# A change to a kernel

A Trainium2 kernel in raw Bass. Each change is traced through the code before it is run; then its result is given, and at the end why.

## The inputs

From the reference program:

~~~python
D_MODEL = 1024
BATCH = 1
SEQ = 512
DEPTH = 2
DEC_BATCH = 8
DEC_SEQ = 4
PAST_LEN = 2048
PAGE_SIZE = 128
N_MIXERS = 2
N_LRU_LAYERS = (DEPTH + 1) // 2
N_SWA_LAYERS = DEPTH // 2
D_RNN = D_MODEL
LRU_BLOCKS = 8
LRU_BLOCK = D_RNN // LRU_BLOCKS
CONV_W = 4
LRU_C = 8.0
N_HEADS = 16
HEAD_DIM = 64
N_KV_HEADS = 2
GROUP = N_HEADS // N_KV_HEADS
WINDOW = 128
BLK = WINDOW
QKV_DIM = (N_HEADS + 2 * N_KV_HEADS) * HEAD_DIM
D_FF = 4 * D_MODEL
ALPHA = (2.0 * DEPTH) ** 0.25
BETA = (8.0 * DEPTH) ** -0.25
LN_EPS = 1e-5
kernel_name = 'hybrid_rglru_swa_sink_decoder_step'
~~~

The reference program's inputs, by name, type and shape:

~~~text
x_prompt: float32 [1, 512, 1024]
x_sample: float32 [8, 4, 1024]
state_lru_h: float32 [1, 8, 1024]
state_lru_conv: float32 [1, 8, 3, 1024]
cache_swa_k: float32 [1, 8, 128, 2, 64]
cache_swa_v: float32 [1, 8, 128, 2, 64]
lru_w_x: float32 [1, 1024, 1024]
lru_b_x: float32 [1, 1024]
lru_w_y: float32 [1, 1024, 1024]
lru_b_y: float32 [1, 1024]
lru_conv_w: float32 [1, 4, 1024]
lru_conv_b: float32 [1, 1024]
lru_w_ga: float32 [1, 8, 128, 128]
lru_b_ga: float32 [1, 8, 128]
lru_w_gi: float32 [1, 8, 128, 128]
lru_b_gi: float32 [1, 8, 128]
lru_lam: float32 [1, 1024]
lru_w_out: float32 [1, 1024, 1024]
lru_b_out: float32 [1, 1024]
swa_w_qkv: float32 [1, 1024, 1280]
swa_b_qkv: float32 [1, 1280]
swa_sinks: float32 [1, 16]
swa_w_o: float32 [1, 1024, 1024]
swa_b_o: float32 [1, 1024]
mlp_w_up: float32 [2, 1024, 4096]
mlp_w_down: float32 [2, 4096, 1024]
ln1_g: float32 [2, 1024]
ln1_b: float32 [2, 1024]
ln2_g: float32 [2, 1024]
ln2_b: float32 [2, 1024]
~~~

## The kernel

This version passes the check below. Parts that the changes do not touch are left out, as marked.

~~~python
import numpy as np
import concourse.bass as bass
from concourse import mybir
from contextlib import ExitStack
F32 = mybir.dt.float32
F32R = mybir.dt.float32r
ALU = mybir.AluOpType
ACT = mybir.ActivationFunctionType
AX = mybir.AxisListType
D = 1024
SEQ, DEC_B, DEC_T = 512, 8, 4
NS = DEC_B * DEC_T
TOK = SEQ + NS
KT = D // 128
DFF = 4 * D
CHUNKS = DFF // 512
# ... lines 17 to 21 left out
EPS = 1e-5
NEG = -1.0e30
HALF = [(0, 256), (256, TOK - 256)]
HW = TOK - 256
# ... lines 26 to 36 left out
def tile_pos(L, h, m):
    return 16 * L + 8 * h + m
# ... lines 39 to 43 left out
BANKS = 8
def build(nc, xp_t, xs_t, vec, w_y, w_x, w_ga, w_gi, w_out, w_qkv, w_o, w_up, w_down,
          ck_t, cache_k, cache_v, y_t, small, k_p, v_p, k_s, v_s):
    ctx = ExitStack()
    with ctx:
        top = [nc.sbuf_base]
        def place(name, shape, dt, at=None):
            size = int(np.prod(shape[1:])) * 4
            if at is None:
                at = (top[0] + 31) // 32 * 32
                top[0] = at + size
            t = nc.alloc_sbuf_tensor_at(name, shape, dt, offset=at)
            t_at[name] = at
            return t
        t_at = {}
# ... lines 59 to 65 left out
        acc = place("acc", [128, KT, TOK], F32)
# ... lines 67 to 72 left out
        ones = place("ones", [128, 128], F32)
# ... lines 74 to 84 left out
        sums = [[place("sum_a", [128, HW], F32, t_at["z"]), place("sumsq_a", [128, HW], F32, t_at["z"] + 4 * HW)],
                [place("sum_b", [128, HW], F32), place("sumsq_b", [128, HW], F32)]]
        sqt = place("sqt", [128, 2, HW], F32, t_at["sq"])
# ... lines 88 to 102 left out
        m_half = 4 * TOK * 4
# ... lines 104 to 112 left out
        v_t = place("v_t", [128, TOK], F32, t_at["m_lo"] + m_half)
        k_t = place("k_t", [128, TOK], F32, t_at["m_lo"] + m_half + 4 * TOK)
        v_tok = place("v_tok", [128, NB, 128], F32, t_at["m_lo"] + m_half + 8 * TOK)
        k_tok = place("k_tok", [128, 128], F32, t_at["m_lo"] + m_half + 8 * TOK + 2048)
        kv_new = place("kv_new", [NS, 2, 128], F32, t_at["m_lo"] + m_half + 8 * TOK + 2560)
        q_a = place("q_a", [128, 4, SEQ], F32, t_at["m_hi"])
        q_b = place("q_b", [128, 4, SEQ], F32, t_at["m_lo"])
        probs = place("probs", [128, PROBS, 4, 256], F32, t_at["sq"])
        sqt_late = place("sqt_late", [128, 2, HW], F32, t_at["z"] + 8 * HW)
# ... lines 122 to 127 stand in the diff
            return (q_a if i < 4 else q_b)[:, i % 4, :]
        bank = ctx.enter_context(nc.psum_tensor("bank", [128, BANKS, 512], F32))
        def sem(name):
            return ctx.enter_context(nc.semaphore(name))
        s_vec = sem("vec_loaded")
        s_xa = [sem(f"x_half_a_loaded_{k}") for k in range(4)]
        s_xb = sem("x_half_b_loaded")
        s_arrived = [sem(f"slab_arrived_{i}") for i in range(STAGES)]
        s_whi, s_wlo = sem("slab_hi_done"), sem("slab_lo_done")
        s_unit = sem("unit_done")
        s_evA, s_evV = sem("read_by_scalar"), sem("read_by_vector")
        s_xhi, s_xlo, s_res0 = sem("x_hi_done"), sem("x_lo_done"), sem("residual_ready")
        s_const = sem("constants_ready")
        s_sp, s_spe = sem("softplus_in"), sem("softplus_exp")
        s_dv = sem("derived_ready")
        s_halo, s_conv = sem("halo_ready"), sem("conv_done")
        s_xchi, s_xclo = sem("xc_hi_done"), sem("xc_lo_done")
        s_root, s_gated = sem("root_ready"), sem("gated_ready")
        s_scan, s_p = sem("scan_done"), sem("product_ready")
        s_phi, s_plo = sem("product_hi_done"), sem("product_lo_done")
        s_gelu = sem("last_gelu_done")
        s_sqt, s_s1, s_s2 = sem("square_ready"), sem("sum_added"), sem("square_added")
        s_var, s_std = sem("variance_ready"), sem("deviation_ready")
        s_xhat, s_y, s_ylo, s_res = sem("normed"), sem("y_ready"), sem("y_lo_done"), sem("residual_done")
        s_yout = [sem("y_out_even"), sem("y_out_odd")]
        s_hhi, s_hsq, s_hlo = sem("hidden_hi"), sem("hidden_sq"), sem("hidden_lo")
        s_tsum = sem("weight_sum_ready")
        s_ssum = sem("token_sum_ready")
        s_scaled = sem("residual_scaled")
        s_shi, s_slo = sem("token_sum_hi_done"), sem("token_sum_lo_done")
        s_cache = sem("cache_loaded")
        s_tok = sem("token_major_transposed")
        s_tokc = sem("token_major_copied")
        s_sc, s_sm, s_max = sem("scores_done"), sem("scores_masked"), sem("max_ready")
        s_exp, s_den, s_nrm = sem("exp_done"), sem("denominators_ready"), sem("probs_normed")
# ... lines 163 to 168 stand in the diff
        def psum(l, c, p, t):
            n = chunk_unit(l, c, {P1: 6, P6: 6, P7: 6, P4: 6, P5: 4, P3: 4, P2: 2}[p])
            return bank[:, (n + t) % BANKS, :]
        def V(name, a=0, n=1):
            at = VEC[name][0]
            return vecs[:, at + a:at + a + n]
        reader = []
        mark = {}
        special = {}
        def plan(name, who, banks=()):
            mark[name] = len(reader)
            for k, b in enumerate(banks):
                special[len(reader) + k] = b
            reader.extend(who)
        def bank_of(n):
            return special[n] if n in special else n % BANKS
        def used_before(n):
            return max(k for k in range(n) if bank_of(k) == bank_of(n))
        for s in range(8):
            plan(("x", s), "AA")
            if s:
                plan(("gate", s - 1), "AAAA")
            plan(("y", s), "AA")
        plan(("gate", 7), "AAAA")
        def ahead(L):
            return 2 if L == 0 else 1
        def plan_tiles(name, L, banks=()):
            plan((name, L, 0), "V" * 8, banks)
            plan((name, L, 1, 0), "V" * ahead(L))
            plan(("ln", L, 0), "AV")
            plan((name, L, 1, 1), "V" * (8 - ahead(L)))
        def plan_mlp(l):
            plan(("ln", 2 * l, 1), "AV")
            plan(("first", l), "A" * 4 + "V" * 8 + "A" * 4 + "V" * 8)
            plan(("loop", l), ("AA-VAAAA-V-V---A" + "V" * 16) * (CHUNKS - 2))
            plan(("last", l), "A" * 4 + "V" * 8 + "A")
            plan(("ln", 2 * l + 1, 0), "AV")
            plan(("last_rest", l), "A" * 3 + "V" * 8)
        def chunk_unit(l, c, at):
# ... lines 208 to 211 left out
            return mark[("last", l)] + at if at < 13 else mark[("last_rest", l)] + at - 13
# ... lines 213 to 221 left out
        def unit_of(name, L, h, m):
            if name == "down":
                return down_unit(L // 2, CHUNKS - 1, h, m)
            if h == 0:
                return mark[(name, L, 0)] + m
            return mark[(name, L, 1, 0)] + m if m < ahead(L) else mark[(name, L, 1, 1)] + m - ahead(L)
        plan_tiles("o", 0)
        plan_mlp(0)
        plan(("ln", 1, 1), "AV")
        plan(("qkv", 0, 0), "AAAA")
        plan(("qkv", 1, 0), "AAAA")
        ab = [(mark[("qkv", 0, 0)] + k) % BANKS for k in range(BANKS)]
        PV, FILL, SCORE, TRANS = (ab[0], ab[3]), ab[1:3], ab[4:6], ab[6:8]
        plan(("qkv", 0, 1), "AAAA", ab[0:4])
        plan(("qkv", 1, 1), "AA", FILL[0:2])
        plan(("qkv", 2, 0), "AA", (PV[1], PV[1]))
        plan(("qkv", 1, 1, 2), "AA", FILL[0:2])
        plan(("qkv", 2, 1), "AA", FILL[0:2])
        def qkv_unit(g, h, t):
# ... lines 241 to 247 stand in the diff
        uv = [w_up[l].rearrange("(k p) c -> p k c", p=128) for l in range(2)]
        dwv = [w_down[l].rearrange("(k p) c -> p k c", p=128) for l in range(2)]
        def quad(view, g, j):
            return view[:, 2 * j:2 * j + 2, 512 * g:512 * g + 512]
        job_at = {}
        jobs = []
# ... lines 254 to 357 left out
        def _(sp):
            def put(st, src):
# ... lines 360 to 363 left out
                sp.dma_start(dst, src).then_inc(s_arrived[st], 16)
            def load(j, src):
                if emptied[j] is not None:
                    sp.wait_ge(s_wlo, emptied[j] + 1)
# ... lines 368 to 374 left out
            def load_down(l, c, i=0):
                for k, emptier in enumerate((T2, T3, T4, B22)):
                    sp.wait_ge(s_wlo, i * SPLITS + (split_no(l, c, emptier) + 1))
                    if k == 0:
                        sp.wait_ge(s_tsum, i * 4 + 4 * ((CHUNKS - 2) * l + c))
                    row = slice(4 * c + k, 4 * c + k + 1) if isinstance(i, int) else bass.ds(i * 4 + (4 * c + k), 1)
                    put(where[split_no(l, c, DOWN[k])][0], dwv[l][:, row, :])
            def load_blocks(l, c, i=0, freed=None):
                for b in range(4):
                    sp.wait_ge(s_wlo, i * SPLITS + freed[b])
# ... lines 385 to 404 left out
            def load_x(k):
                sp.dma_start(acc[:, 2 * k:2 * k + 2, 0:256],
# ... lines 407 to 415 left out
            for p in range(4):
                if p == 0:
                    sp.dma_start(acc[:, :, 256:512],
                                 xp_t[:, 256:512].rearrange("(k p) t -> p k t", p=128)).then_inc(s_xb, 16)
                    sp.dma_start(acc[:, :, 512:TOK], xs_t.rearrange("(k p) t -> p k t", p=128)).then_inc(s_xb, 16)
# ... lines 421 to 424 left out
                sp.wait_ge(s_wlo, emptied[j] + 1)
                st = where[j][0]
                dst = stage[:, st, 0:512].rearrange("p (b g c) -> p b g c", b=2, g=2)
                for n, w in enumerate((w_ga, w_gi)):
                    sp.dma_start(dst[:, :, n, :], w[2 * p:2 * p + 2].rearrange("b i j -> i b j"))\
# ... lines 430 to 437 left out
            sp.wait_ge(s_tokc, 3)
            sp.dma_start(k_p, k_tok[:, :]).then_inc(s_kv_kept, 16)
            sp.dma_start(v_p, v_tok[:, NB - 1, :]).then_inc(s_kv_kept, 16)
            for n, dst in ((0, k_s), (1, v_s)):
                for b in range(DEC_B):
                    sp.dma_start(dst[b, WIN - DEC_T:WIN, :], kv_new[DEC_T * b:DEC_T * b + DEC_T, n, :])\
# ... lines 444 to 454 stand in the diff
        def split_targets(j):
            kind, w = jobs[j]
            st = where[j][0]
            if kind == "g":
                p = (j - 4) // 5
                return gate_hi[:, p % 2, :], gate_lo[:, p % 2, :], stage[:, st, 0:512]
# ... lines 461 to 464 left out
        def _(act):
            A = nc.scalar.activation
            seq = [0]
            def ordered(ins):
                seq[0] += 1
                ins.then_inc(s_seqA, 1)
                return seq[0]
# ... lines 472 to 490 left out
            def unit(n):
                act.wait_ge(s_unit, n + 1)
                return bank[:, bank_of(n), :]
# ... lines 494 to 512 left out
            def chain_gates(s):
# ... lines 514 to 523 left out
                act.wait_ge(s_evA, read_by(m0 + 4, "A"))
            def chain_decay(s):
                p, (_, n) = s // 2, HALF[s % 2]
                for t in range(2):
                    m = 2 * p + t
                    last = ordered(A(decay[:, t, :n], th_r[:, t, :n], ACT.Exp, bias=dv[:, 2, m:m + 1],
                                     scale=dv[:, 2, m:m + 1]))
                act.wait_ge(s_seqA, last)
                for t in range(2):
                    m = 2 * p + t
                    last = ordered(A(th_r[:, t, :n], th_r[:, t, :n], ACT.Tanh, bias=dv[:, 3, m:m + 1],
                                     scale=dv[:, 3, m:m + 1]))
                return last
            def chain_root(s, last):
                _, n = HALF[s % 2]
                act.wait_ge(s_seqA, last)
                A(th_r[:, :, :n], th_r[:, :, :n], ACT.Sqrt).then_inc(s_root, 1)
# ... lines 541 to 544 left out
            def copy_u(s, t):
# ... lines 546 to 551 left out
                A(u[:, t, 3:3 + 256], src[:, 0:256], ACT.Identity, bias=V("b_x", 2 * p + t)).then_inc(s_evA, 1)
            def gelu(s, t):
                p, (_, n) = s // 2, HALF[s % 2]
                A(z[:, s % 2, t, :n], unit(mark[("y", s)] + t)[:, :n], ACT.Gelu_apprx_tanh,
                  bias=V("b_y", 2 * p + t)).then_inc(s_evA, 1)
# ... lines 557 to 559 left out
            for s in range(8):
                h, (_, n) = s % 2, HALF[s % 2]
                act.wait_ge(s_halo, s + 1)
                if s == 0:
                    act.wait_ge(s_sp, 1)
                    A(tiny[:, 2, :], tiny[:, 1, :], ACT.Exp, scale=-1.0).then_inc(s_spe, 1)
# ... lines 566 to 577 left out
                if s >= 1:
                    chain_gates(s - 1)
                    last = chain_decay(s - 1)
# ... lines 581 to 606 left out
            last = chain_decay(7)
            def square(L, h, m):
                c0, n = HALF[h]
                pos = tile_pos(L, h, m)
                act.wait_ge(s_evV, read_by(unit_of("down" if L % 2 else "o", L, h, m) + 1, "V"))
                if pos >= 2:
                    act.wait_ge(s_s2, pos - 1)
                A((sqt_late if L == 2 else sqt)[:, pos % 2, :n], acc[:, m, c0:c0 + n], ACT.Square).then_inc(s_sqt, 1)
# ... lines 615 to 617 left out
            act.wait_ge(s_evA, read_by(mark[("y", 7)] + 2, "A"))
# ... lines 619 to 622 left out
            def norm_stats(L, h):
                _, n = HALF[h]
                m0 = mark[("ln", L, h)]
                idx = 2 * L + h
                if idx:
                    act.wait_ge(s_xhat, 4 * idx)
                A(mean[:, :n], unit(m0)[:, :n], ACT.Copy).then_inc(s_evA, 1)
                act.wait_ge(s_var, idx + 1)
                A(rstd[:, :n], msq[:, :n], ACT.Sqrt).then_inc(s_std, 1)
            def norm_apply(L, h, beside=lambda t: None):
                c0, n = HALF[h]
                idx = 2 * L + h
                for k in range(KT):
                    act.wait_ge(s_xhat, 4 * idx + k // 2 + 1)
                    g, b = V("ln_g", L * KT + k), V("ln_b", L * KT + k)
                    xhat = acc[:, k, c0:c0 + n]
                    if L < 3:
                        A(x_hi[:, k, c0:c0 + n], xhat, ACT.Identity, bias=b, scale=g)
                        A(xhat, xhat, ACT.Identity, bias=b, scale=g).then_inc(s_y, 1)
                    elif k % 2 == 0:
                        A(xhat, xhat, ACT.Identity, bias=b, scale=g).then_inc(s_yout[0], 1)
                    if k % 2:
                        beside(k // 2)
# ... lines 646 to 662 left out
            def up(l, q, c=0, i=0):
# ... lines 664 to 668 left out
                A(relu[:, q % 2, :n], bank[:, n0 % BANKS, :n], ACT.Relu).then_inc(s_evA, 1)
                act.wait_ge(s_evA, i * 8 + read_by(n0 + 1, "A"))
                A(m_hi[:, q % 4, c0:c0 + n], relu[:, q % 2, :n], ACT.Square).then_inc(s_hhi, 1)
# ... lines 672 to 682 left out
            def chunk(l, c, i=0):
# ... lines 684 to 704 left out
                A(h21[:, :, :], bank[:, b0:b0 + 2, 0:HW], ACT.Relu).then_inc(s_evA, 1)
# ... lines 706 to 712 left out
            def scale_residual(l, h):
# ... lines 714 to 718 left out
                for t in range(4):
                    a = acc[:, 2 * t:2 * t + 2, c0:c0 + n]
                    A(a, a, ACT.Copy, scale=ALPHA).then_inc(s_scaled, 1)
# ... lines 722 to 804 left out
            def take_transposes(o):
# ... lines 806 to 809 left out
                if step_width(TILES[o]) > WIN:
                    ordered(ins)
                    rows = NS if TILES[o] == 16 else 128
                    ins = A(probs_t[0:rows, o % 2, 1, :], bank[0:rows, TRANS[1], :], ACT.Copy)
# ... lines 814 to 831 left out
            A(v_tok[:, :, :], bank[:, FILL[0], :].rearrange("p (n d) -> p n d", n=NB), ACT.Copy).then_inc(s_tokc, 1)
            act.wait_ge(s_tok, 2)
            A(k_tok[:, :], bank[:, FILL[1], 0:128], ACT.Copy).then_inc(s_tokc, 1)
            A(kv_new[:, :, :], bank[0:NS, FILL[1], 128:384].rearrange("p (n d) -> p n d", n=2), ACT.Copy)\
# ... lines 836 to 838 left out
            for o in range(2, 17):
# ... lines 840 to 848 left out
                if o == DEC:
                    act.wait_ge(s_rows, 1)
                    A(rows16[:, :, :, :], bank[:, PV[o % 2], 0:256].rearrange("p (v b d) -> p v b d", v=2, b=2),
                      ACT.Copy).then_inc(s_rowsc, 1)
                for v in mixed_now(o):
                    take_mixed(v)
                if late_now(o) is not None:
# ... lines 856 to 863 stand in the diff
            seq = [0]
            def ordered(ins):
                seq[0] += 1
                ins.then_inc(s_seqV, 1)
                dve.wait_ge(s_seqV, seq[0])
            def split(js):
                for j in js:
                    hi, lo, raw = split_targets(j)
                    dve.wait_ge(s_whi, j + 1)
                    vt.tensor_tensor(lo, raw, hi.bitcast(F32), ALU.subtract).then_inc(s_wlo, 1)
            def split_in(l, c, k, i=0):
# ... lines 875 to 877 left out
                vt.tensor_tensor(lo, raw, hi.bitcast(F32), ALU.subtract).then_inc(s_wlo, 1)
            def weight_sum(l, c, k, i=0):
# ... lines 880 to 893 left out
                vt.tensor_tensor(dst, a, b, ALU.subtract).then_inc(s_tsum, 1)
            def halves(k):
                return x_hi[:, k:k + 4, 0:256].bitcast(F32), x_lo[:, k:k + 4, 0:256].bitcast(F32)
            def token_sums_12(l):
                hi, lo = halves(0)
                dve.wait_ge(s_y, 8 * (4 * l + 1) + 8)
                vt.tensor_tensor(raw_a[:, :, :], acc[:, 0:4, 256:TOK], acc[:, 4:8, 256:TOK], ALU.add).then_inc(s_ssum, 1)
                dve.wait_ge(s_ssum, 4 * l + 1)
                seq[0] += 1
                vt.tensor_copy(raw_b[:, :, 256:HW], raw_a[:, :, 256:HW]).then_inc(s_seqV, 1)
                ordered(vt.tensor_tensor(raw_b[:, :, 0:256], raw_a[:, :, 0:256], hi, ALU.subtract))
                vt.tensor_tensor(raw_b[:, :, 0:256], raw_b[:, :, 0:256], lo, ALU.subtract).then_inc(s_ssum, 1)
            def token_sum_3(l, part):
                hi, lo = halves(0)
                if part == 0:
                    dve.wait_ge(s_slo, 4 * l + 1)
                    seq[0] += 2
                    vt.tensor_copy(raw_a[:, :, 256:HW], acc[:, 0:4, 512:TOK]).then_inc(s_seqV, 1)
                    vt.tensor_tensor(raw_a[:, :, 0:256], acc[:, 0:4, 256:512], hi, ALU.subtract).then_inc(s_seqV, 1)
                else:
                    dve.wait_ge(s_seqV, seq[0])
                    vt.tensor_tensor(raw_a[:, :, 0:256], raw_a[:, :, 0:256], lo, ALU.subtract).then_inc(s_ssum, 1)
            def token_sum_4(l):
# ... lines 917 to 919 left out
                vt.tensor_tensor(raw_b[:, :, 0:256], raw_b[:, :, 0:256], lo, ALU.add).then_inc(s_ssum, 1)
            def token_lo(l, n, lo, hi, raw):
                dve.wait_ge(s_shi, 4 * l + n)
                vt.tensor_tensor(lo, raw, hi.bitcast(F32), ALU.subtract).then_inc(s_slo, 1)
# ... lines 924 to 926 left out
            def x_split(h, ks=range(4)):
                c0, n = HALF[h]
                for k in ks:
                    dve.wait_ge(s_xhi, 4 * h + k + 1)
                    vt.tensor_tensor(x_lo[:, 2 * k:2 * k + 2, c0:c0 + n], acc[:, 2 * k:2 * k + 2, c0:c0 + n],
                                     x_hi[:, 2 * k:2 * k + 2, c0:c0 + n].bitcast(F32), ALU.subtract).then_inc(s_xlo, 1)
            vt.memset(ones[:, :], 1.0 / D).then_inc(s_const, 1)
# ... lines 934 to 957 left out
            def derive():
# ... lines 959 to 965 left out
                vt.tensor_scalar(dv[:, 2, :], f, -4.0, None, ALU.mult).then_inc(s_dv, 1)
            def halo(s):
# ... lines 968 to 972 left out
                else:
                    at = VEC["conv_state"][0] + 2 * p * DEC_B * 3
                    state = vecs[:, at:at + 2 * DEC_B * 3].rearrange("p (t b k) -> p t b k", t=2, b=DEC_B)
                    for t in range(2):
                        seq[0] += 1
                        vt.tensor_copy(us[:, t, :, 0:3], state[:, t]).then_inc(s_seqV, 1)
                    vt.tensor_copy(u[:, :, 0:3], u[:, :, 256:259]).then_inc(s_halo, 1)
            def gated(s):
                _, n = HALF[s % 2]
                dve.wait_ge(s_evA, read_by(mark[("gate", s)] + 4, "A"))
                vt.scalar_tensor_tensor(th_g[:, :, :n], th_g[:, :, :n], 1.0, xc[s % 2][:, :, :n], ALU.add, ALU.mult)\
                    .then_inc(s_gated, 1)
            def recur(s):
# ... lines 986 to 1007 left out
                for t in range(2):
                    m = 2 * p + t
                    seq[0] += 1
                    vt.tensor_copy(out_small[:, m, 0:1], th_r[:, t, 255:256]).then_inc(s_seqV, 1)
                    if h == 1:
                        seq[0] += 1
                        vt.tensor_copy(out_small[:, m, 1:9], th_r[:, t, 256 + DEC_T - 1:n:DEC_T]).then_inc(s_seqV, 1)
                if s < 7:
                    dve.wait_ge(s_evA, read_by(mark[("y", s)] + 2, "A"))
                else:
                    dve.wait_ge(s_gelu, 1)
                vt.tensor_tensor(z[:, s % 2, :, :n], th_r[:, :, :n], z[:, s % 2, :, :n], ALU.mult).then_inc(s_p, 1)
# ... lines 1020 to 1023 left out
            for s in range(8):
# ... lines 1025 to 1031 left out
                dve.wait_ge(s_evA, read_by(mark[("x", s)] + 2, "A"))
                if s >= 2:
                    dve.wait_ge(s_xclo, s - 1)
                for k in range(CONV):
                    for t in range(2):
# ... lines 1037 to 1039 left out
                        if k == 0:
                            ins = vt.tensor_scalar(xp, u[:, t, 0:256], wk, V("conv_b", m), ALU.mult, ALU.add)
                        else:
                            ins = vt.scalar_tensor_tensor(xp, u[:, t, k:k + 256], wk, xp, ALU.mult, ALU.add)
                        if h == 1:
                            seq[0] += 1
                            ins.then_inc(s_seqV, 1)
                            xs = xcs[:, t, 256:n].rearrange("p (b t) -> p b t", t=DEC_T)
                            if k == 0:
                                ins = vt.tensor_scalar(xs, us[:, t, :, 0:DEC_T], wk, V("conv_b", m), ALU.mult, ALU.add)
                            else:
                                ins = vt.scalar_tensor_tensor(xs, us[:, t, :, k:k + DEC_T], wk, xs, ALU.mult, ALU.add)
                        if k == CONV - 1 and t == 1:
                            ins.then_inc(s_conv, 1)
                        else:
                            seq[0] += 1
                            ins.then_inc(s_seqV, 1)
                    if k < CONV - 1:
                        dve.wait_ge(s_seqV, seq[0])
                if h == 1:
                    for t in range(2):
                        m = 2 * p + t
                        rows = out_small[:, m, 9:36].rearrange("p (b k) -> p b k", k=3)
                        seq[0] += 2
                        vt.tensor_copy(rows[:, 0, :], u[:, t, 256:259]).then_inc(s_seqV, 1)
                        vt.tensor_copy(rows[:, 1:9, :], us[:, t, :, DEC_T:DEC_T + 3]).then_inc(s_seqV, 1)
# ... lines 1066 to 1075 left out
                        split(next_jobs(s)[1:2])
                    recur(s - 1)
                split(next_jobs(s)[1 + h if s < 7 else 1:])
            def tile_done(L, h, m, src, n_read):
                c0, n = HALF[h]
                if n_read > 8:
                    dve.wait_ge(s_evV, n_read - 8)
# ... lines 1083 to 1088 stand in the diff
                s1 = sums[h][0]
                if m == 0:
                    vt.tensor_copy(s1[:, :n], acc[:, m, c0:c0 + n]).then_inc(s_s1, 1)
                else:
                    vt.tensor_tensor(s1[:, :n], acc[:, m, c0:c0 + n], s1[:, :n], ALU.add).then_inc(s_s1, 1)
            def norm_stats(L, h):
                _, n = HALF[h]
                m0 = mark[("ln", L, h)]
                idx = 2 * L + h
                dve.wait_ge(s_evA, read_by(m0 + 1, "A"))
                ordered(vt.tensor_tensor(msq[:, :n], mean[:, :n], mean[:, :n], ALU.mult))
                vt.tensor_tensor(msq[:, :n], unit(m0 + 1)[:, :n], msq[:, :n], ALU.subtract).then_inc(s_evV, 1)
                dve.wait_ge(s_evV, read_by(m0 + 2, "V"))
                vt.tensor_scalar(msq[:, :n], msq[:, :n], 0.0, EPS, ALU.max, ALU.add).then_inc(s_var, 1)
            def norm_apply(L, h, after_low=lambda t: None, after_mult=lambda t: None, after_centre=lambda: None,
                           after_root=lambda: None):
                c0, n = HALF[h]
                idx = 2 * L + h
                def pair(a, t):
                    return a[:, 2 * t:2 * t + 2, c0:c0 + n]
                def wide(a):
                    return a[:, 0:n].rearrange("p (o n) -> p o n", o=1).broadcast_to([128, 2, n])
                def low(t):
                    if L == 3:
                        return
                    dve.wait_ge(s_y, 8 * idx + 2 * t + 2)
                    vt.tensor_tensor(pair(x_lo, t), pair(acc, t), pair(x_hi, t).bitcast(F32), ALU.subtract)\
                        .then_inc(s_ylo, 2)
                for t in range(4):
                    seq[0] += 1
                    vt.tensor_tensor(pair(acc, t), pair(acc, t), wide(mean), ALU.subtract).then_inc(s_seqV, 1)
                after_centre()
                dve.wait_ge(s_std, idx + 1)
                ordered(vt.reciprocal(rstd[:, :n], rstd[:, :n]))
                after_root()
                for t in range(4):
                    vt.tensor_tensor(pair(acc, t), pair(acc, t), wide(rstd), ALU.mult).then_inc(s_xhat, 1)
                    after_mult(t)
                for t in range(4):
                    low(t)
                    after_low(t)
            def add_tile(name, L, h, m):
                n0 = unit_of(name, L, h, m)
                tile_done(L, h, m, unit(n0), read_by(n0 + 1, "V"))
# ... lines 1133 to 1148 left out
            def up(l, q, c=0, i=0):
# ... lines 1150 to 1152 left out
                dve.wait_ge(s_evA, i * 8 + read_by(n0 + 1, "A"))
# ... lines 1154 to 1158 left out
                vt.tensor_tensor(m_lo[:, q % 4, c0:c0 + n], h_sq[:, q % 2, :n],
                                 m_hi[:, q % 4, c0:c0 + n].bitcast(F32), ALU.subtract).then_inc(s_hlo, 1)
            def accumulate(l, c, h, m, i=0):
# ... lines 1162 to 1165 left out
                dve.wait_ge(s_evV, i * 19 + (read_by(n0, "V") - 8))
                if c == 0:
                    dve.wait_ge(s_scaled, 8 * l + 4 * h + m // 2 + 1)
                vt.tensor_tensor(a, bank[:, n0 % BANKS, :n], a, ALU.add).then_inc(s_evV, 1)
            def accumulate_pair(l, h, m):
# ... lines 1171 to 1176 left out
                vt.tensor_tensor(a, bank[:, b0:b0 + 2, :n], a, ALU.add).then_inc(s_evV, 2)
            def combine(l, c, i, at, p, kept, kept_at):
                n0 = chunk_unit(l, c, at)
                dve.wait_ge(s_unit, i * 32 + (n0 + 1))
                dve.wait_ge(s_evA, i * 7 + read_by(chunk_unit(l, c, kept_at + 2), "A"))
                w = kept.shape[2]
                vt.tensor_tensor(kept, both(l, c, p)[:, :, 0:w], kept, ALU.add).then_inc(s_evV, 1)
# ... lines 1184 to 1186 left out
            def relu_sq(l, c, i, kept, at):
                dve.wait_ge(s_evV, i * 19 + read_by(chunk_unit(l, c, at) + 1, "V"))
                vt.scalar_tensor_tensor(kept, kept, 0.0, kept, ALU.max, ALU.mult).then_inc(s_hsq, 2)
            def hidden_lo(l, c, i, n, t, h):
                c0, w = HALF[h]
                dve.wait_ge(s_hhi, i * 8 + ((CHUNKS * l + c) * 8 + 2 * n + 2))
                vt.tensor_tensor(m_lo[:, t:t + 2, c0:c0 + w], (h11, h12, h21, h22)[n][:, :, 0:w],
                                 m_hi[:, t:t + 2, c0:c0 + w].bitcast(F32), ALU.subtract).then_inc(s_hlo, 2)
            def chunk_up(l, c, i=0):
# ... lines 1196 to 1211 left out
                dve.wait_ge(s_evA, i * 7 + read_by(chunk_unit(l, c, 16), "A"))
# ... lines 1213 to 1234 left out
            def mlp(l):
# ... lines 1236 to 1246 left out
                def sums(t):
# ... lines 1248 to 1292 left out
                    add_tile("down", L, 0, m)
# ... lines 1294 to 1305 left out
                        add_tile("down", L, 1, 2 * t - 2)
                        add_tile("down", L, 1, 2 * t - 1)
# ... lines 1308 to 1310 left out
                    add_tile("down", L, 1, m)
# ... lines 1312 to 1329 left out
            def mask_max(o):
# ... lines 1331 to 1338 left out
                if T < 16:
                    mk = V("mask", 2 * WIN - w, w).rearrange("p (o c) -> p o c", o=1).broadcast_to([128, 4, w])
                    vt.tensor_tensor(pr, src, mk, ALU.add).then_inc(s_sm, 1)
                else:
                    mk = V("mask_rows", 0, 2 * w).rearrange("p (b c) -> p b c", b=2)
                    for v in range(2):
                        ins = vt.tensor_tensor(pr[:, 2 * v:2 * v + 2, :], src[:, 2 * v:2 * v + 2, :], mk, ALU.add)
                        if v == 0:
                            seq[0] += 1
                            ins.then_inc(s_seqV, 1)
                    ins.then_inc(s_sm, 1)
                sink = V("sinks", 4 * (T % 4), 4) if T < 16 else V("sink_rows", 0, 4)
                dve.wait_ge(s_sm, o + 1)
                ordered(vt.tensor_reduce(st[:, 0, :], pr, AX.X, ALU.max))
                ordered(vt.tensor_tensor(st[:, 0, :], st[:, 0, :], sink, ALU.max))
                seq[0] += 1
                vt.tensor_tensor(st[:, 3, :], sink, st[:, 0, :], ALU.subtract).then_inc(s_seqV, 1)
                vt.tensor_scalar(st[:, 1, :], st[:, 0, :], -1.0, None, ALU.mult).then_inc(s_max, 1)
            def denominators(o):
                st = stat[:, o % 4]
                dve.wait_ge(s_exp, o + 1)
                ordered(vt.tensor_tensor(st[:, 5, :], st[:, 2, :], st[:, 4, :], ALU.add))
                vt.reciprocal(st[:, 6, :], st[:, 5, :]).then_inc(s_den, 1)
            def mixed_lo(o):
# ... lines 1363 to 1365 left out
                vt.tensor_tensor(dst, src, hi.bitcast(F32), ALU.subtract).then_inc(s_olo, 1)
# ... lines 1367 to 1380 left out
                if late_now(o) is not None:
                    dve.wait_ge(s_res, 16)
                    add_tile("o", 2, 0, late_now(o))
                for v in mixed_now(o):
                    mixed_lo(v)
                if o + 2 < 17:
                    denominators(o + 2)
# ... lines 1388 to 1395 stand in the diff
            seq = [0]
            pool.wait_ge(s_vec, 16)
            def residual0(h, ks=range(KT)):
                c0, n = HALF[h]
                for k in ks:
                    pool.wait_ge(s_xlo, 4 * h + k // 2 + 1)
                    pt.tensor_scalar(acc[:, k, c0:c0 + n], acc[:, k, c0:c0 + n], ALPHA, V("b_out", k),
                                     ALU.mult, ALU.add).then_inc(s_res0, 1)
            residual0(0, range(6))
            def low_product(s):
                p, (c0, n) = s // 2, HALF[s % 2]
                pool.wait_ge(s_phi, s + 1)
                pt.tensor_tensor(m_lo[:, 2 * p:2 * p + 2, c0:c0 + n], z[:, s % 2, :, :n],
                                 m_hi[:, 2 * p:2 * p + 2, c0:c0 + n].bitcast(F32), ALU.subtract).then_inc(s_plo, 1)
            for s in range(8):
# ... lines 1411 to 1418 left out
                pt.tensor_tensor(xc_lo[:, :, :n], xcs[:, :, :n], xc_hi[:, :, :n].bitcast(F32), ALU.subtract)\
# ... lines 1420 to 1425 left out
            def add_square(L, h, m):
                _, n = HALF[h]
                pos = tile_pos(L, h, m)
                s2 = sums[h][1]
                squares = sqt_late if L == 2 else sqt
                pool.wait_ge(s_sqt, pos + 1)
                if pos:
                    pool.wait_ge(s_s2, pos)
                if m == 0:
                    pt.tensor_copy(s2[:, :n], squares[:, pos % 2, :n]).then_inc(s_s2, 1)
                else:
                    pt.tensor_tensor(s2[:, :n], squares[:, pos % 2, :n], s2[:, :n], ALU.add).then_inc(s_s2, 1)
            def residual(L, h):
                c0, n = HALF[h]
                idx = 2 * L + h
                for k in range(KT):
                    a = acc[:, k, c0:c0 + n]
                    if L == 1:
                        pool.wait_ge(s_ylo, 8 * 3 + (k + 1 if h else 2))
                        pt.tensor_scalar(a, a, ALPHA, V("b_o", k), ALU.mult, ALU.add).then_inc(s_res, 1)
                    elif k % 2:
                        pool.wait_ge(s_xhat, 4 * idx + k // 2 + 1)
                        pt.tensor_scalar(a, a, V("ln_g", L * KT + k), V("ln_b", L * KT + k), ALU.mult, ALU.add)\
                          .then_inc(s_yout[1], 1)
            def tiles(L):
                for pos in range(KT if L else 0, 2 * KT):
                    if (L, pos) == (0, 4):
                        low_product(7)
                    add_square(L, pos // KT, pos % KT)
            def mlp(l):
                L = 2 * l + 1
                for m in range(KT):
# ... lines 1458 to 1467 stand in the diff
            pool.dma_start(kc_t[:, :, :], ck_t).then_inc(s_cache, 16)
            pool.dma_start(vc[:, :, :], cache_v.rearrange("b s c -> s b c")).then_inc(s_cache, 16)
            pool.dma_start(k_s[:, 0:WIN - DEC_T, :], cache_k[:, DEC_T:WIN, :]).then_inc(s_kept, 16)
            pool.dma_start(v_s[:, 0:WIN - DEC_T, :], cache_v[:, DEC_T:WIN, :]).then_inc(s_kept, 16)
            pool.dma_start(small, out_small[:, :, :]).then_inc(s_kept, 16)
            mlp(0)
            def normalise(o):
                w = step_width(TILES[o])
                pool.wait_ge(s_den, o + 1)
                for e in range(4):
                    pr = probs[:, o % PROBS, e, 0:w]
                    pt.tensor_scalar(pr, pr, stat[:, o % 4, 6, e:e + 1], 1.0, ALU.mult, ALU.mult).then_inc(s_nrm, 1)
            for o in range(4):
                normalise(o)
            for o in range(2, 17):
                j = w_o_slab(o)
                if j is not None:
# ... lines 1485 to 1487 left out
                    pt.tensor_tensor(lo, raw, hi.bitcast(F32), ALU.subtract).then_inc(s_wlo, 1)
# ... lines 1489 to 1496 left out
        def _(pe):
            mm = nc.tensor.matmul
            def free_bank(n):
                if n >= BANKS:
                    prev = used_before(n)
                    who = reader[prev]
                    pe.wait_ge(s_evA if who == "A" else s_evV, read_by(prev + 1, who))
            def product(n, width, pieces, gate={}):
                out = bank[:, bank_of(n), :width]
                last = len(pieces) - 1
                for k, (wh, wl, xh, xl) in enumerate(pieces):
# ... lines 1508 to 1539 left out
            def norm_sums(L, h):
                _, n = HALF[h]
                n0 = mark[("ln", L, h)]
                pe.wait_ge(s_s1, tile_pos(L, h, 7) + 1)
                free_bank(n0)
                mm(bank[:, n0 % BANKS, :n], ones[:, :], sums[h][0][:, :n], start=True, stop=True).then_inc(s_unit, 1)
                pe.wait_ge(s_s2, tile_pos(L, h, 7) + 1)
                free_bank(n0 + 1)
                mm(bank[:, (n0 + 1) % BANKS, :n], ones[:, :], sums[h][1][:, :n], start=True, stop=True)\
                    .then_inc(s_unit, 1)
# ... lines 1550 to 1681 left out
            def down(l, c, h, w0, i=0):
# ... lines 1683 to 1760 left out
            def down_bank(l, c, h, m, i):
                if h == 0 and 0 < c < CHUNKS - 1:
                    if m < 6:
                        reads = (0, P2 + 2, P3 + 2)[m // 2]
                        pe.wait_ge(s_evV, i * 19 + read_by(chunk_unit(l, c, reads), "V"))
                    else:
                        pe.wait_ge(s_evA, i * 7 + read_by(chunk_unit(l, c, 16), "A"))
                else:
                    loop_bank(down_unit(l, c, h, m), i)
            def loop_bank(n, i):
                prev = n - BANKS
                if reader[prev] == "A":
                    pe.wait_ge(s_evA, i * 7 + read_by(prev + 1, "A"))
                else:
                    pe.wait_ge(s_evV, i * 19 + read_by(prev + 1, "V"))
            def mlp(l):
                j0, w0 = job_at[("mlp", l)]
                idx = 4 * l
                last = CHUNKS - 1
# ... lines 1780 to 1802 left out
            def scores(o):
                T, b0 = TILES[o], SCORE[0]
                if o:
                    pe.wait_ge(s_sm, o)
                    pe.wait_ge(s_evA, read_by(qk_units(T) + 1, "A"))
                else:
                    pe.wait_ge(s_evA, read_by(qkv_unit(1, 0, 1) + 1, "A"))
# ... lines 1810 to 1841 left out
            def values(o):
# ... lines 1843 to 1848 left out
                if o == 1:
                    pe.wait_ge(s_evA, read_by(qkv_unit(2, 0, 1) + 1, "A"))
# ... lines 1851 to 1895 left out
            ident = V("ident", 0, 128)
            qkv_group(0, 0, lambda: norm_sums(1, 1))
# ... lines 1898 to 1903 left out
            pe.wait_ge(s_evA, read_by(qkv_unit(1, 0, 3) + 1, "A"))
# ... lines 1905 to 1909 left out
            pe.wait_ge(s_evA, read_by(qkv_unit(2, 0, 0) + 1, "A"))
            for n in range(NB):
                ins = nc.tensor.transpose(bank[:, FILL[0], 128 * n:128 * n + 128], v_t[:, 128 * n:128 * n + 128], ident)
            ins.then_inc(s_tok, 1)
            nc.tensor.transpose(bank[:, FILL[1], 0:128], k_t[:, SEQ - 128:SEQ], ident)
            nc.tensor.transpose(bank[0:NS, FILL[1], 128:256], k_t[:, SEQ:TOK], ident)
            nc.tensor.transpose(bank[0:NS, FILL[1], 256:384], v_t[:, SEQ:TOK], ident).then_inc(s_tok, 1)
            qkv(2, 0, 1)
            values(0)
            for o in range(2, 17):
# ... lines 1920 to 1928 left out
                    qkv(2, 1, o - 5)
                elif late_now(o) is not None:
                    late_tile(late_now(o))
                if o == DEC:
                    decode_rows()
                for v in mixed_now(o):
                    if v != DEC:
# ... lines 1936 to 1942 stand in the diff
           swa_w_qkv, swa_b_qkv, swa_sinks, swa_w_o, swa_b_o,
           mlp_w_up, mlp_w_down, ln1_g, ln1_b, ln2_g, ln2_b):
    import concourse.bacc as bacc
    from concourse.bass_utils import run_bass_kernel_spmd
    (x_prompt, x_sample, state_lru_h, state_lru_conv, cache_swa_k, cache_swa_v, lru_w_x, lru_b_x, lru_w_y, lru_b_y,
     lru_conv_w, lru_conv_b, lru_w_ga, lru_b_ga, lru_w_gi, lru_b_gi, lru_lam, lru_w_out, lru_b_out, swa_w_qkv,
     swa_b_qkv, swa_sinks, swa_w_o, swa_b_o, mlp_w_up, mlp_w_down, ln1_g, ln1_b, ln2_g, ln2_b) = map(np.asarray, (
# ... lines 1950 to 1970 left out
    parts = {
        "b_y": tiles(lru_b_y), "b_x": tiles(lru_b_x), "conv_w": tiles(lru_conv_w[0]), "conv_b": tiles(lru_conv_b),
        "b_ga": tiles(lru_b_ga.reshape(1, D)), "b_gi": tiles(lru_b_gi.reshape(1, D)), "lam": tiles(lru_lam),
        "b_out": tiles(lru_b_out), "b_o": tiles(swa_b_o),
        "ln_g": tiles(np.stack([ln1_g[0], ln2_g[0], ln1_g[1], ln2_g[1]])),
        "ln_b": tiles(np.stack([ln1_b[0], ln2_b[0], ln1_b[1], ln2_b[1]])),
        "b_qkv": tiles(swa_b_qkv[:, cols]), "h0": tiles_first(state_lru_h[0]),
        "conv_state": tiles_first(state_lru_conv[0].reshape(-1, D)),
        "sinks": np.broadcast_to(sinks.reshape(NKV, GRP // 2, 2).transpose(1, 0, 2).reshape(1, 16), (128, 16)),
        "sink_rows": np.stack([sinks[v][head_of_row] for v in (0, 0, 1, 1)], axis=1),
        "mask": mask, "mask_rows": rows.reshape(128, -1), "ident": np.eye(128, dtype=np.float32),
# ... lines 1982 to 2009 left out
~~~

## The check

Each version is built for the chip and then run in the instruction-level simulator with its race detector on. The run must end, and the outputs must be finite and agree with the reference within bounds. A version can fail by a data race, a semaphore race, a deadlock, NaN or inf, wrong values, a read of memory that it has not written, or a refusal by the build. The simulator fills memory that was never written with NaN and refuses most reads of bytes that still belong to an earlier tile.

## Change 1, to the kernel above

~~~diff
--- before.py
+++ after.py
@@ -122,6 +122,8 @@
         probs_t = place("probs_t", [128, 2, 2, 512], F32, t_at["gate_hi"])
         stat = place("stat", [128, 4, 8, 4], F32, t_at["xc_lo"])
         rows16 = place("rows16", [128, 2, 2, HD], F32, t_at["xc_lo"] + 512)
+        fin = place("fin", [96, 12], F32, t_at["u"])
+        diag = place("diag", [96, 3, 96], F32, t_at["u"] + 64)
         q_s = place("q_s", [128, DEC_B, KT, DEC_T], F32, t_at["xc_hi"])
         assert t_at["sq"] + PROBS * 4096 <= t_at["sum_b"]
         def q_tile(i):
@@ -163,6 +165,9 @@
         s_pt, s_pt_read = sem("probs_transposed"), sem("probs_t_copied")
         s_pv, s_ohi, s_olo = sem("values_done"), sem("mixed_hi"), sem("mixed_lo")
         s_rows, s_rowsc = sem("decode_rows_done"), sem("decode_rows_copied")
+        s_fin, s_finsq, s_finvar = sem("final_sums_done"), sem("final_mean_squared"), sem("final_variance_ready")
+        s_finstd, s_diag, s_finroot = sem("final_deviation_ready"), sem("diagonal_ready"), sem("final_root_spread")
+        s_yfin = sem("y_out_vector")
         s_out, s_kept, s_kv_kept = sem("trunk_written"), sem("states_written"), sem("new_keys_values_written")
         s_seqA, s_seqV, s_seqP = sem("scalar_order"), sem("vector_order"), sem("pool_order")
         block = ctx.enter_context(nc.Block())
@@ -241,7 +246,7 @@
             return mark[("qkv", 1, 1, 2)] + t - 2 if (g, h) == (1, 1) and t >= 2 else mark[("qkv", g, h)] + t
         plan_tiles("o", 2, [FILL[m % 2] for m in range(KT)])
         plan_mlp(1)
-        plan(("ln", 3, 1), "AV")
+        mean_bank, column_bank, square_bank, root_bank = (bank_of(unit_of("down", 3, 1, m)) for m in range(4))
         def read_by(n, who):
             return sum(1 for r in reader[:n] if r == who)
         yv, xv, ov, qv, pv = (w.rearrange("(k p) c -> p k c", p=128) for w in (w_y, w_x, w_out, w_qkv, w_o))
@@ -444,11 +449,17 @@
                       .then_inc(s_kv_kept, 16)
             load_quad(("o", 1, 1), pv, 1)
             load_mlp(1)
-            for h, (c0, n) in enumerate(HALF):
-                for k in range(KT):
-                    sp.wait_ge(s_yout[k % 2], 4 * h + k // 2 + 1)
-                    sp.dma_start(y_t[128 * k:128 * k + 128, c0:c0 + n], acc[:, k, c0:c0 + n]).then_inc(s_out, 16)
-            sp.wait_ge(s_out, 16 * 2 * KT)
+            c0, n = HALF[0]
+            for k in range(KT):
+                sp.wait_ge(s_yout[k % 2], k // 2 + 1)
+                sp.dma_start(y_t[128 * k:128 * k + 128, c0:c0 + n], acc[:, k, c0:c0 + n]).then_inc(s_out, 16)
+            c0, n = HALF[1]
+            for t in range(4):
+                sp.wait_ge(s_yout[0], 4 + t + 1)
+                sp.wait_ge(*((s_yout[1], 4 + t + 1) if t < 2 else (s_yfin, t - 1)))
+                sp.dma_start(y_t[256 * t:256 * t + 256, c0:c0 + n].rearrange("(k p) c -> p k c", p=128),
+                             acc[:, 2 * t:2 * t + 2, c0:c0 + n]).then_inc(s_out, 16)
+            sp.wait_ge(s_out, 16 * (KT + 4))
             sp.wait_ge(s_kept, 16 * 3)
             sp.wait_ge(s_kv_kept, 16 * (2 + 2 * DEC_B))
         SUMS = (T1, T3, T2, T4)
@@ -856,8 +867,14 @@
                     square(2, 0, late_now(o))
             tiles(2, (), next_slabs(("mlp", 1)))
             mlp(1)
-            norm_stats(3, 1)
-            norm_apply(3, 1)
+            act.wait_ge(s_fin, 2)
+            A(fin[:, 0:3], bank[0:96, column_bank, 0:3], ACT.Square).then_inc(s_finsq, 1)
+            act.wait_ge(s_finvar, 1)
+            A(fin[:, 4:7], fin[:, 4:7], ACT.Sqrt).then_inc(s_finstd, 1)
+            for k in range(0, KT, 2):
+                act.wait_ge(s_xhat, 4 * 7 + k // 2 + 1)
+                a = acc[:, k, 256:TOK]
+                A(a, a, ACT.Identity, bias=V("ln_b", 3 * KT + k), scale=V("ln_g", 3 * KT + k)).then_inc(s_yout[0], 1)
         @block.vector
         def _(dve):
             vt = nc.vector
@@ -1083,6 +1100,8 @@
                 vt.tensor_tensor(acc[:, m, c0:c0 + n], src[:, :n], acc[:, m, c0:c0 + n], ALU.add)\
                     .then_inc(s_evV, 1)
                 pos = tile_pos(L, h, m)
+                if (L, h, m) == (3, 1, KT - 1):
+                    return
                 dve.wait_ge(s_evV, n_read)
                 if pos:
                     dve.wait_ge(s_s1, pos)
@@ -1388,8 +1407,39 @@
             dve.wait_ge(s_wlo, job_at[("o", 1, 0)][0] + 8)
             tiles("o", 2, (), next_slabs(("mlp", 1)))
             mlp(1)
-            norm_stats(3, 1)
-            norm_apply(3, 1)
+            def columns(t):
+                return acc[:, 2 * t:2 * t + 2, 256:TOK]
+            def spread(b):
+                return bank[:, b, 0:HW].rearrange("p (o n) -> p o n", o=1).broadcast_to([128, 2, HW])
+            def centre(t):
+                dve.wait_ge(s_sqt, tile_pos(3, 1, 2 * t + 1) + 1)
+                seq[0] += 1
+                vt.tensor_tensor(columns(t), columns(t), spread(mean_bank), ALU.subtract).then_inc(s_seqV, 1)
+            dve.wait_ge(s_fin, 1)
+            centre(0)
+            centre(1)
+            dve.wait_ge(s_fin, 3)
+            dve.wait_ge(s_finsq, 1)
+            ordered(vt.tensor_tensor(fin[:, 4:7], bank[0:96, square_bank, 0:3], fin[:, 0:3], ALU.subtract))
+            vt.tensor_scalar(fin[:, 4:7], fin[:, 4:7], 0.0, EPS, ALU.max, ALU.add).then_inc(s_finvar, 1)
+            centre(2)
+            dve.wait_ge(s_finstd, 1)
+            ordered(vt.reciprocal(fin[:, 8:11], fin[:, 4:7]))
+            vt.tensor_tensor(diag[:, :, :], V("ident", 0, 96)[0:96, :].rearrange("p (o n) -> p o n", o=1)
+                             .broadcast_to([96, 3, 96]),
+                             fin[:, 8:11].rearrange("p (b o) -> p b o", o=1).broadcast_to([96, 3, 96]), ALU.mult)\
+                .then_inc(s_diag, 1)
+            centre(3)
+            dve.wait_ge(s_seqV, seq[0])
+            dve.wait_ge(s_finroot, 1)
+            for t in range(4):
+                vt.scalar_tensor_tensor(columns(t), columns(t), float(D), spread(root_bank), ALU.mult, ALU.mult)\
+                    .then_inc(s_xhat, 1)
+            for k in (5, 7):
+                dve.wait_ge(s_xhat, 4 * 7 + k // 2 + 1)
+                a = acc[:, k, 256:TOK]
+                vt.tensor_scalar(a, a, V("ln_g", 3 * KT + k), V("ln_b", 3 * KT + k), ALU.mult, ALU.add)\
+                  .then_inc(s_yfin, 1)
         @block.gpsimd
         def _(pool):
             pt = nc.gpsimd
@@ -1458,10 +1508,16 @@
                     add_square(L, 0, m)
                 if l:
                     residual(L, 0)
-                for m in range(KT):
+                for m in range(KT - l):
                     add_square(L, 1, m)
-                if l == 0:
-                    residual(L, 0)
+                if l:
+                    for k in (1, 3):
+                        pool.wait_ge(s_xhat, 4 * 7 + k // 2 + 1)
+                        a = acc[:, k, 256:TOK]
+                        pt.tensor_scalar(a, a, V("ln_g", 3 * KT + k), V("ln_b", 3 * KT + k), ALU.mult, ALU.add)\
+                          .then_inc(s_yout[1], 1)
+                    return
+                residual(L, 0)
                 residual(L, 1)
             tiles(0)
             pool.wait_ge(s_unit, down_unit(0, CHUNKS - 2, 0, 7) + 1)
@@ -1936,7 +1992,28 @@
                         values(v)
             project(1)
             mlp(1)
-            norm_sums(3, 1)
+            mean_of, squares_of = sums[1]
+            pe.wait_ge(s_s1, tile_pos(3, 1, 6) + 1)
+            mm(bank[:, mean_bank, 0:HW], ones[:, :], mean_of[:, :], start=True, stop=False)
+            pe.wait_ge(s_evV, read_by(unit_of("down", 3, 1, 7) + 1, "V"))
+            mm(bank[:, mean_bank, 0:HW], ones[:, :], acc[:, KT - 1, 256:TOK], start=False, stop=True).then_inc(s_fin, 1)
+            for b in range(3):
+                out = bank[0:96, column_bank, b:b + 1]
+                mm(out, mean_of[:, 96 * b:96 * b + 96], ones[:, 0:1], start=True, stop=False)
+                ins = mm(out, acc[:, KT - 1, 256 + 96 * b:352 + 96 * b], ones[:, 0:1], start=False, stop=True)
+            ins.then_inc(s_fin, 1)
+            last = tile_pos(3, 1, 7)
+            pe.wait_ge(s_s2, last)
+            pe.wait_ge(s_sqt, last + 1)
+            for b in range(3):
+                out = bank[0:96, square_bank, b:b + 1]
+                mm(out, squares_of[:, 96 * b:96 * b + 96], ones[:, 0:1], start=True, stop=False)
+                ins = mm(out, sqt[:, last % 2, 96 * b:96 * b + 96], ones[:, 0:1], start=False, stop=True)
+            ins.then_inc(s_fin, 1)
+            pe.wait_ge(s_diag, 1)
+            for b in range(3):
+                ins = mm(bank[:, root_bank, 96 * b:96 * b + 96], ones[0:96, :], diag[:, b, :], start=True, stop=True)
+            ins.then_inc(s_finroot, 1)
 def kernel(x_prompt, x_sample, state_lru_h, state_lru_conv, cache_swa_k, cache_swa_v,
            lru_w_x, lru_b_x, lru_w_y, lru_b_y, lru_conv_w, lru_conv_b,
            lru_w_ga, lru_b_ga, lru_w_gi, lru_b_gi, lru_lam, lru_w_out, lru_b_out,
~~~

### Trace

1. Hunks in order.
- Layout: `fin` [96,12] at `u`, `diag` [96,3,96] at `u`+64.
- Seven semaphores are added.
- The `("ln", 3, 1)` plan goes; four banks are named from down units (3,1,0..3).
- SP: the half 1 output becomes four 2-tile DMAs, and the `s_out` total changes.
- ACT: `fin` square, `fin` root, even tiles of the affine.
- `tile_done`: returns early for (3,1,7), so no `s_s1` step there.
- DVE: centring, variance, `diag`, scaling, tiles 5 and 7.
- Pool: seven squares for (3,1), then tiles 1 and 3.
- PE: mean, column mean, column squares and root spread replace `norm_sums(3, 1)`.

2. Space and shapes. TOK = 544 and HW = 288 = 3·96. `fin` takes 48 bytes, so it ends before 64. `diag` takes 3·96·4 = 1152 bytes and ends at `u`+1216. `u` is sliced as `u[:, :, 256:259]` over two tiles, so it holds at least 2·259·4 = 2072 bytes. The new tensors fit. What else overlays `u` in the last MLP is left out. `fin` is first written after `s_fin` ≥ 2. That needs the PE past every down product and DVE past every down tile, so hidden-layer buffers have had their readers. A clash would need a tenant alive after that, and none is printed.

3. Banks. `plan(("last_rest", l), "A" * 3 + "V" * 8)` is now the last plan. `down_unit` is partly left out, but eight consecutive V units fit m = 0..7 and occupy eight different banks. Could the mean product overwrite an unread bank? PE waits `s_s1` ≥ `tile_pos(3, 1, 6) + 1` = 48+8+6+1 = 63. `tile_done` adds tile 6 to the sum only after `dve.wait_ge(s_evV, n_read)`, so units m = 0..6 have been read. DVE may still be reading unit 7, whose bank differs from all four named ones. That closes it.

4. Mean. `sum_b` holds tiles 0..6 at `s_s1` = 63, and the early return makes 63 its final value, so no later write meets the PE read. The second product waits `s_evV` at `read_by(unit 7 + 1, "V")`, the increment on the write of `acc[:, 7]`. `start=True, stop=False` then `start=False, stop=True` target the same 288 columns with no other matmul between. With `ones` = 1/1024 the result is the full mean on 128 partitions.

5. Column forms. For b = 0,1,2 the stationary operand is `mean_of[:, 96b:96b+96]` and the moving one is `ones[:, 0:1]`; the output is [96,1]. Token 256+96b+j lands on partition j, column b. Does b = 1's `start=True` damage column 0? The Trainium skill's PSUM page says the first flag clears bits over the bank and quadrants but leaves data. Group 0 has already finished its second product, so nothing further accumulates there. The same holds for columns 1 and 2. The `acc` slices are 256:352, 352:448 and 448:544, matching the sum slices.

6. Squares. Position 63 is (3,1,7). Pool runs `range(KT - l)` = 7 for l = 1, so the last addition is position 62 and `s_s2` ends at 63. PE waits `s_s2` ≥ 63 and `s_sqt` ≥ 64. Does ACT's square 63 hang? It waits `s_s2` ≥ `pos - 1` = 62, reached by position 61. It writes slot 1, whose previous content, position 61, has been added. PE reads `sqt[:, 1, ...]`, and L = 3 selects `sqt`, not `sqt_late`. The square calls in ACT's MLP are in omitted lines; the former statistics needed all eight of them.

7. Centring and WAR. `centre(t)` waits `s_sqt` ≥ 56+2t+2: 58, 60, 62, 64, so ACT has read both tiles. PE reads `acc[:, 7]` in the mean product (fin 1) and in the column product (fin 2). `centre(3)` follows `dve.wait_ge(s_fin, 3)`. `centre(0)` and `centre(1)` touch tiles 0..3, which PE does not read directly. DVE's own sum reads of tiles 0..6 ended before `s_s1` = 63, hence before fin 1.

8. Bank conflicts. DVE centres from `mean_bank` while PE writes `column_bank`, `square_bank` or later `root_bank`; these are different banks. ACT reads `column_bank` after fin 2, when PE has moved to `square_bank`. DVE reads `square_bank` after fin 3, and `root_bank` after `s_finroot`. No pair shares a bank.

9. Variance chain. ACT writes `fin[:, 0:3]`, then `s_finsq`; DVE waits for it and subtracts, with one PSUM and one SBUF input, inside `ordered`. The clamp adds EPS in place and gives `s_finvar`. ACT takes the root in place and gives `s_finstd`. DVE writes the reciprocal to 8:11 inside `ordered`, then forms `diag`. `ordered` waits on the whole `seq[0]`, including the increments of `centre`, each of which really adds one. Both inputs of the `diag` product start at partition 0, so they share a quadrant, as the Trainium skill's VectorE page asks. `fin` column 3 is never read.

10. Cycle check. PE fin 3 needs squares from ACT and Pool; neither waits for the new DVE values before supplying them. `s_finsq` needs fin 2; `s_finvar` needs fin 3 and `s_finsq`; then `s_finstd`, `s_diag` and `s_finroot` follow. `centre(2)` and `centre(3)` need only squares already issued. No edge returns.

11. Spread. K = 96, M = 128, N = 96 per b: `ones[0:96, :]` against the diagonal gives rstd/1024 in columns 96b..96b+95. DVE computes (x · 1024) · that. Is every centred value complete? `dve.wait_ge(s_seqV, seq[0])` precedes the scaling. PE's reads of `diag` follow `s_diag`.

12. Affine counts. Index 7 starts from `s_xhat` = 28, and the scaling takes it to 29..32. ACT k = 0,2,4,6 waits 29,30,31,32; Pool k = 1,3 waits 29,30; DVE k = 5,7 waits 31,32. Each tile is written once, in a pair already scaled. All eight tiles are covered. The Pool operands are SBUF only.

13. Output. For half 0, both `s_yout` semaphores reach 4, and the waits are `k // 2 + 1`. For half 1, `s_yout[0]` waits 5..8; `s_yout[1]` waits 5 and 6, given by Pool; `s_yfin` waits 1 and 2, given by DVE. Each semaphore has one engine as producer. The DMA sides are both [128,2,288], and rows 256t+128k+p match tile 2t+k. `s_out` totals 8+4 = 12 DMAs, so 192 is exact.

14. Removed waits. `norm_stats(3,1)` and `norm_apply(3,1)` consumed `s_var`, `s_std`, `s_unit` and the last `s_evA` and `s_evV` readings; nothing printed waits on those last counts. In Pool's `mlp`, l = 0 still runs `residual(L, 0)` and `residual(L, 1)`, since only the l = 1 branch returns; half 0 of L = 3 is still done earlier.

15. Weighing. No fault was found. The riskiest new access is PE's direct read of `acc[:, KT - 1]` against `centre(3)`, closed by `dve.wait_ge(s_fin, 3)`. The remaining doubt is the hidden tenancy of `u` and the omitted ACT square calls. The forecast is a pass.

Verdict before the run: it passes the check (chance of passing: 88 in 100).

### Result

The version passed the check. It also gave the right result on a Trainium2 chip.

## Why change 1 passed

A near version failed with a data race:

~~~text
PsumBankConflict: PSUM bank conflict (core 0): Activation READ(bank) and the earlier PE WRITE(bank) both use PSUM bank 3, partitions 0-31, and nothing orders them: the earlier instruction is PE instruction #8299 and engine Activation is only synchronized with PE instructions through #8293.
Prior Instruction I-12644 :  PE Matmult out=[dt.float32@bank_set+1542:[[4096, 96], [1, 1]]] in=[dt.float32@ones_62_set:[[128, 128], [1, 1]], dt.float32@sqt_78_set+480:[[576, 128], [1, 96]]] start_tensor_calc=False stop_tensor_calc=True tile_size=(128, 128) tile_position=(0, 0)  update:S[final_sums_done]++1
[cut]
~~~

From that version to this one:

~~~diff
--- before.py
+++ after.py
@@ -247,5 +247,5 @@
         plan_tiles("o", 2, [FILL[m % 2] for m in range(KT)])
         plan_mlp(1)
-        mean_bank, column_bank, root_bank = (bank_of(unit_of("down", 3, 1, m)) for m in range(3))
+        mean_bank, column_bank, square_bank, root_bank = (bank_of(unit_of("down", 3, 1, m)) for m in range(4))
         def read_by(n, who):
             return sum(1 for r in reader[:n] if r == who)
@@ -1421,5 +1421,5 @@
             dve.wait_ge(s_fin, 3)
             dve.wait_ge(s_finsq, 1)
-            ordered(vt.tensor_tensor(fin[:, 4:7], bank[0:96, column_bank, 4:7], fin[:, 0:3], ALU.subtract))
+            ordered(vt.tensor_tensor(fin[:, 4:7], bank[0:96, square_bank, 0:3], fin[:, 0:3], ALU.subtract))
             vt.tensor_scalar(fin[:, 4:7], fin[:, 4:7], 0.0, EPS, ALU.max, ALU.add).then_inc(s_finvar, 1)
             centre(2)
@@ -2007,5 +2007,5 @@
             pe.wait_ge(s_sqt, last + 1)
             for b in range(3):
-                out = bank[0:96, column_bank, 4 + b:5 + b]
+                out = bank[0:96, square_bank, b:b + 1]
                 mm(out, squares_of[:, 96 * b:96 * b + 96], ones[:, 0:1], start=True, stop=False)
                 ins = mm(out, sqt[:, last % 2, 96 * b:96 * b + 96], ones[:, 0:1], start=False, stop=True)
~~~

The easiest place to break is ACT squaring the column means while PE goes on to the column squares. ACT waits only `act.wait_ge(s_fin, 2)` and reads `bank[0:96, column_bank, 0:3]`. The square products are then gated by `s_s2` and `s_sqt`, never by ACT's read. What keeps this right is `out = bank[0:96, square_bank, b:b + 1]`, a separate bank: the naming line now takes four down units instead of three, `square_bank` from the third (m = 2), and `root_bank` moves to the fourth.

The near version wrote `bank[0:96, column_bank, 4 + b:5 + b]`: other columns, same bank. The message fits. Offset 1542 is 3·512 + 6, so bank 3, column 6, which is b = 2. The operand `sqt_78_set+480` is 288 + 192, slot 1 at b = 2. PE #8299 is six products after #8293, the last one ACT is synchronized with through `s_fin` 2.

The rule comes from the message. The Trainium skill's PSUM page agrees: two engines must not use one bank and quadrant at once, disjoint columns included. DVE's read was safe in both versions through `dve.wait_ge(s_fin, 3)` and `dve.wait_ge(s_finsq, 1)`. The passing version was right on the chip; the near version there is not run.

The trace in hindsight. The forecast was right. Step 8 decided it: ACT reads `column_bank` after fin 2 "when PE has moved to `square_bank`", which is exactly the line that differs in the near version. Recounted: positions 62 and 63, `s_s1` and `s_s2` ending at 63, `centre` waits 58, 60, 62, 64, `s_xhat` 29 to 32, and 12 DMAs giving 192 all hold. Steps 2, 3 and 6 rested partly on left-out lines: the tenants of `u`, the body of `down_unit`, and ACT's square calls in its MLP. The pass settles these doubts for the simulator, and the chip's right result agrees with it.

To carry over. When a statistic is split into several PE products read by another engine partway through, check that later products not ordered after that read go to a different PSUM bank; disjoint columns of the same bank and quadrant are not enough.
